# A change to a kernel

A Trainium2 kernel in raw Bass. Each change is traced through the code before it is run; then its result is given, and at the end why.

## The inputs

From the reference program:

~~~python
D_MODEL = 2048
BATCH = 1
SEQ = 256
DEPTH = 1
DEC_BATCH = 8
DEC_SEQ = 16
PAST_LEN = 128
CHUNK = 64
Q_BLOCK = 128
SPARSE_Q_BLOCK = CHUNK
MLA_HEADS = D_MODEL // 256
MLA_NOPE = 128
MLA_ROPE = 64
MLA_V = 128
KV_LORA = 512
DSA_HEADS = D_MODEL // 256
DSA_HEAD_DIM = 128
IDX_HEADS = 16
IDX_DIM = 64
TOPK_MAX = 256
N_BUCKETS = 32
MAX_DISTANCE = 128
ROPE_THETA = 10000.0
EPS = 1e-6
WIDTH_A = MLA_HEADS * MLA_V
WIDTH_B = DSA_HEADS * DSA_HEAD_DIM
MIX_WIDTH = WIDTH_A + WIDTH_B
IN_SPLITS = (MLA_HEADS * (MLA_NOPE + MLA_ROPE), KV_LORA, MLA_ROPE, WIDTH_A,
             WIDTH_B, WIDTH_B, WIDTH_B, IDX_HEADS * IDX_DIM, IDX_DIM, IDX_HEADS, WIDTH_B)
IN_WIDTH = sum(IN_SPLITS)
kernel_name = "hybrid_mla_dsa_streaming_step"
_drawn_inputs = setup_inputs
def setup_inputs(seed: int = 0) -> dict:
    key = jax.random.key(seed)
    ks = jax.random.split(key, 24)
    nrm = lambda k, shape, s=1.0: jax.random.normal(k, shape, jnp.float32) * s
    return {
        "x_prompt": nrm(ks[0], (BATCH, SEQ, D_MODEL)),
        "x_sample": nrm(ks[1], (DEC_BATCH, DEC_SEQ, D_MODEL)),
        "cache_mla_ckv": nrm(ks[2], (DEPTH, DEC_BATCH, PAST_LEN, KV_LORA)),
        "cache_mla_krope": nrm(ks[3], (DEPTH, DEC_BATCH, PAST_LEN, MLA_ROPE)),
        "cache_dsa_k": nrm(ks[4], (DEPTH, DEC_BATCH, PAST_LEN, DSA_HEADS, DSA_HEAD_DIM)),
        "cache_dsa_v": nrm(ks[5], (DEPTH, DEC_BATCH, PAST_LEN, DSA_HEADS, DSA_HEAD_DIM)),
        "cache_idx_k": nrm(ks[6], (DEPTH, DEC_BATCH, PAST_LEN, IDX_DIM)),
        "c_prompt": nrm(ks[7], (BATCH, D_MODEL)),
        "c_sample": nrm(ks[8], (DEC_BATCH, D_MODEL)),
        "w_ada": nrm(ks[9], (DEPTH, D_MODEL, 3 * D_MODEL), 0.5 * D_MODEL ** -0.5),
        "b_ada": nrm(ks[10], (DEPTH, 3 * D_MODEL), 0.02),
        "ln_gain": 1.0 + nrm(ks[11], (DEPTH, D_MODEL), 0.02),
        "w_in": nrm(ks[12], (DEPTH, D_MODEL, IN_WIDTH), D_MODEL ** -0.5),
        "mla_kv_gain": 1.0 + nrm(ks[13], (DEPTH, KV_LORA), 0.02),
        "w_uk": nrm(ks[14], (DEPTH, MLA_HEADS, MLA_NOPE, KV_LORA), KV_LORA ** -0.5),
        "w_uv": nrm(ks[15], (DEPTH, MLA_HEADS, MLA_V, KV_LORA), KV_LORA ** -0.5),
        "rel_bias": nrm(ks[16], (N_BUCKETS, DSA_HEADS), 0.5),
        "out_gain_a": 1.0 + nrm(ks[17], (DEPTH, WIDTH_A), 0.02),
        "out_gain_b": 1.0 + nrm(ks[18], (DEPTH, WIDTH_B), 0.02),
        "w_out": nrm(ks[19], (DEPTH, MIX_WIDTH, D_MODEL), MIX_WIDTH ** -0.5),
        "final_gain": 1.0 + nrm(ks[20], (D_MODEL,), 0.02),
    }
def setup_inputs(seed=0):
    import zlib
    import numpy as np
    out = dict(_drawn_inputs(seed))
    spreads = {}
    factors = {'mla_kv_gain': 7.98,
     'out_gain_a': 156.158,
     'out_gain_b': 162.162,
     'final_gain': 23.331,
     'cache_mla_ckv': 8.0,
     'cache_mla_krope': 8.0}
    for name, (base, spread) in spreads.items():
        noise = np.random.default_rng([zlib.crc32(name.encode()), seed]).standard_normal(out[name].shape)
        drawn = base * np.exp(spread * noise) if base else spread * noise
        out[name] = __import__('jax').numpy.asarray(drawn.astype(out[name].dtype))
    for name, factor in factors.items():
        out[name] = (out[name] * factor).astype(out[name].dtype)
    return out
~~~

## The kernel

This version passes the check below. Parts that the changes do not touch are left out, as marked.

~~~python
from contextlib import ExitStack
import numpy as np
import concourse.bass as bass
from concourse import mybir
F32 = mybir.dt.float32
F32R = mybir.dt.float32r
ALU = mybir.AluOpType
ACT = mybir.ActivationFunctionType
AX = mybir.AxisListType
P = 128
D = 2048
KT = D // P
NT = 3
TOK = NT * P
SEQ, DB, DS, PAST = 256, 8, 16, 128
HEADS, HD, ROPE, LORA = 8, 128, 64, 512
CB = LORA // P
IH, IE = 16, 64
NKEY = PAST + DS
# ... lines 20 to 26 left out
MLA_SCALE = float(HD + ROPE) ** -0.5
# ... lines 28 to 32 left out
RAW, ARAW, SPLIT = 8, 8, 4
# ... lines 34 to 78 left out
    slots, before, counts, last = [], [], [0, 0], {}
# ... lines 80 to 93 left out
        at = order.index(u)
# ... lines 95 to 123 left out
    out, before, ring = [], [], 0
# ... lines 125 to 141 left out
        before.append([sum(x.count(b) for x in out) for b in mine])
# ... lines 143 to 153 left out
def plan():
    rows = [[] for _ in UNITS]
    def put(u, *steps):
        rows[u] += steps
# ... lines 158 to 187 left out
    run(u + 2, "qrT", 2)
    put(u + 4, ("qrsT", 0))
# ... lines 190 to 195 left out
    run(u + HEADS + 1, "vm", 4)
    u = max(u + HEADS + 5, LAST_UNIT["qn", 3] + 1)
    for h in range(HEADS + 2):
        for kind, lag in (("mp", 0), ("mt", 1), ("mv", 2)):
# ... lines 200 to 211 left out
    for n in range(DB + 3):
        if n == 1 or 3 <= n < DB + 2:
            put(u + n, ("sp", max(n - 2, 0)))
        if n >= 3:
            put(u + n, ("so", n - 3))
        if n == 0 or 2 <= n <= DB:
# ... lines 218 to 223 stand in the diff
            put(u + n + (n > 0), ("ld_cn", n))
        if n + 3 < DB:
            put(u + n + (n > 0), ("ld_ck", n + 3))
    u += DB + 3
    run(u, "oa", 2)
    put(u + 1, ("ld_kic", 0), ("ld_skew", 0))
    put(u + 4, ("wsel", 0))
    u += 2
    assert u <= LAST_UNIT["qi", 0]
    run(u, "osq", 8)
    put(u + 8, ("ysq", 0))
    put(u + 6, ("kic", 0))
# ... lines 236 to 243 left out
    for n, v in enumerate((dense("qi", 0, 0), dense("qi", 1, 0), dense("qi", 1, 1), dense("qi", 2, 0),
                           dense("qi", 3, 0), dense("qi", 3, 1))):
        rows[v].insert(0, ("ip", n))
# ... lines 247 to 373 left out
def program(nc, i, o, ctx):
# ... lines 375 to 385 left out
    w_lo = nc.alloc_sbuf_tensor_at("w_lo", [P, RAW, UCOL], F32R, offset=raw_at)
# ... lines 387 to 389 left out
    eye_gains = fixed("eye", [P, P + 64])
    eye, gcol = eye_gains[:, 0:P], eye_gains[:, P:P + 64]
    comb = fixed("comb", [P, DB, NKEY])
# ... lines 393 to 398 left out
    hankel_s = fixed("hankel_s", [P, NKEY])
# ... lines 400 to 404 left out
    def at(name, kib, shape, dt=F32):
        off = u0 + int(kib * 1024)
        assert off + 4 * int(np.prod(shape[1:])) <= 229344, name
        return nc.alloc_sbuf_tensor_at(name, shape, dt, offset=off)
# ... lines 409 to 418 left out
    kvg = at("kvg", 84, [P, LORA])
    ckvn = at("ckvn", 46, [P, NT, LORA])
# ... lines 421 to 427 left out
    sqj = at("sqj", 70, [P, LORA])
    qnT = at("qnT", 16, [P, HEADS, TOK])
    qrT = at("qrT", 28, [P, 4, SEQ])
    qrsT = at("qrsT", 33, [P, DB, HEADS, DS])
# ... lines 432 to 435 left out
    vm = at("vm", 54, [P, 2, HEADS * HD])
    wuk = at("wuk", 62, [P, 2, LORA])
    wukT = at("wukT", 66, [P, 2, CB, HD])
    probs = at("probs", 70, [P, 2, 3 * P])
    probsT = at("probsT", 73, [P, 2, 3 * P])
    stage = at("stage", 76, [P, NT, 512])
    o_aT = at("o_aT", 82, [P, HEADS, TOK])
# ... lines 443 to 449 stand in the diff
    q_iT = at("q_iT", 16, [P, HEADS, SEQ])
    q_isT = at("q_isT", 24, [P, DB, HEADS, DS])
    idx = at("idx", 33, [P, NT, SEQ])
    work = at("work", 36, [P, NT, SEQ])
    nsel = at("nsel", 39, [P, NT, SEQ])
    mx8 = at("mx8", 42, [P, 8])
    rl = [at("rl0", 58, [P, 512]), at("rl1", 42.25, [P, 512])]
    rls = at("rls", 70, [P, 4, 2, NKEY])
    osq = at("osq", 62, [P, 2, TOK])
# ... lines 459 to 464 left out
    osqs = [osq, at("osq_b", 42, [P, 2, TOK])]
# ... lines 466 to 474 left out
    kcT = [at("kcT0", 28, [P, HEADS, NKEY]), at("kcT1", 61.5, [P, HEADS, NKEY])]
# ... lines 476 to 489 left out
    bank = {n: nc.alloc_psum_tensor(f"bank{n}", [P, 512], F32) for n in "STO"}
# ... lines 491 to 493 left out
    nsel_d = nc.dram_tensor("mask_scratch", [P, NKEY], F32).ap()
    wi_d = nc.dram_tensor("wi_scratch", [P, IH], F32).ap()
    gate_d = nc.dram_tensor("ada_gate_scratch", [9, D], F32).ap()
    g_d = nc.dram_tensor("gate_scratch", [16, P, TOK], F32).ap()
    sems = {}
    def sem(name):
# ... lines 500 to 506 stand in the diff
    free = {b: sem(f"bank_{b}_free") for b in "STO"}
    def raw_of(u):
        slot = SLOT[u]
        return raw[:, slot, :] if slot < RAW else araw[(slot - RAW) // 4][:, (slot - RAW) % 4, :]
    def unit_view(t, slot, kind, per):
# ... lines 512 to 521 left out
    out_rows = {
        "y": (o["y_p"][0].rearrange("(t p) d -> p t d", p=P), o["y_s"].rearrange("b t d -> (b t) d")),
        "ckv": (o["ckv_p"][0, 0].rearrange("(t p) d -> p t d", p=P), o["ckv_s"][0].rearrange("b t d -> (b t) d")),
# ... lines 525 to 534 left out
    def filled(eng, kind, n, b=None):
        b = b or STEP_BANKS[kind][-1]
        eng.wait_ge(full[b], USES[kind, n, b] + 1)
# ... lines 538 to 542 left out
        for b, before in zip(BANKS[c], BEFORE[c]):
# ... lines 544 to 552 left out
    def _(sp):
        def x_load(t):
            sp.dma_start(x_sb[:, t, :], x_rows[0][:, t] if t < 2 else x_rows[1]).then_inc(sem(f"x_in{t}"), 16)
        x_load(0)
        sp.dma_start(c_cols[:], i["c_turned"]).then_inc(sem("c_in"), 16)
        sp.dma_start(eye_gains[:], i["eye_gains"]).then_inc(sem("eye_in"), 16)
        x_load(1)
        x_load(2)
        for u in LOADS:
# ... lines 562 to 564 left out
            if kind == "ada":
                second = UNITS.index((c, k + 1))
                if SLOT_BEFORE[second] is not None:
                    sp.wait_ge(unit_used, SLOT_BEFORE[second] + 1)
                sp.dma_start(araw[(slot - RAW) // 4][:, (slot - RAW) % 4:(slot - RAW) % 4 + 2, :],
                             i["ada_pairs"][j, k // 2].rearrange("p (n w) -> p n w", n=2)).then_inc(raw_loaded[slot], 16)
                continue
            if SLOT_BEFORE[u] is not None:
                sp.wait_ge(unit_used, SLOT_BEFORE[u] + 1)
            w = per * unit_cols(kind)
            sp.dma_start(raw_of(u)[:, 0:w], i["units"][PLAIN_OF[u], :, 0:w]).then_inc(raw_loaded[slot], 16)
        for t in range(NT):
            rows = out_rows["y"][0][:, t] if t < 2 else out_rows["y"][1]
            for name, cols in (("y_lo", slice(0, D // 2)), ("y_hi", slice(D // 2, D))):
                if t == NT - 1 and name == "y_lo":
                    continue
                sp.wait_ge(sem(name), t + 1)
                sp.dma_start(rows[:, cols], res[:, t, cols]).then_inc(sem("y_out"), 16)
        sp.wait_ge(sem("y_out"), 16 * 2 * NT)
    @block.gpsimd
    def _(pool):
        pool.memset(ones[:], 1.0).then_inc(sem("ones_set"), 1)
        def load(dst, src, name):
            pool.dma_start(dst, src).then_inc(sem(name), 16)
# ... lines 589 to 605 left out
        def ld_skew(_):
            pool.wait_ge(sem("skew_out"), 16)
            for h in range(HEADS):
                load(hankel_s[DS * h:DS * (h + 1), :],
                     bass.AP(skew_d.tensor, h * P * NDELTA + P - 1, [[NDELTA - 1, DS], [1, NKEY]]), "hankel_s_in")
        def ld_mask(_):
            pool.wait_ge(sem("nsel_ready"), NT)
            load(nsel_d, nsel[:, 2, 0:NKEY], "mask_out")
            pool.wait_ge(sem("mask_out"), 16)
            for h in range(HEADS):
                load(comb[DS * h:DS * (h + 1), :, :],
                     bass.AP(nsel_d.tensor, 0, [[NKEY, DS], [DS * NKEY, DB], [1, NKEY]]), "comb_in")
# ... lines 618 to 632 left out
        def ld_kvg(_):
            filled(pool, "xT", 5)
            filled(pool, "xS", 5)
            load(kvg[:], bass.AP(i["mla_kv_gain"].tensor, 0, [[0, P], [1, LORA]]), "kvg_in")
# ... lines 637 to 639 left out
        def ld_ukT(h):
            if h == 0:
                filled(pool, "qrsT", 0)
# ... lines 643 to 649 left out
        def ld_krc(_):
            filled(pool, "mp", HEADS - 1)
            load(krcT[0:ROPE, :, 0:P], i["krope_t"], "krcT_in")
        def ld_ckT(b):
            if b == 0:
                filled(pool, "ql", HEADS - 1)
            if b >= 3:
                filled(pool, "ss", b - 3)
            load(ckvcT[:, b % 3, :, 0:P], i["ckv_t"][b], f"ckvcT_in{b % 3}")
        def ld_ck(b):
            if b == 0:
                pool.wait_ge(sem("ckv_out"), 32)
            if b >= 4:
                filled(pool, "so", b - 4)
            load(ckvc[:, b % 4, :], i["cache_mla_ckv"][0, b], f"ckvc_in{b % 4}")
        def ld_cn(b):
            if b == 0:
# ... lines 667 to 673 stand in the diff
                load(kicT[IE * n:IE * (n + 1), :, 0:P], i["idx_k_t"], "kicT_in")
            pool.memset(wsel[:], 0.0).then_inc(sem("wsel_zero"), 1)
        def ld_g(n):
            if n == 0:
                filled(pool, "oa", 1)
            if GL <= n < 8:
# ... lines 680 to 725 left out
        def yh(n):
# ... lines 727 to 730 left out
            nc.gpsimd.tensor_tensor(hT_lo[:, n, :], src[:, n % 8, :], hT_hi[:, n, :].bitcast(F32),
                                    ALU.subtract).then_inc(sem("hT_ready"), 1)
# ... lines 733 to 751 left out
        for u, (c, k) in enumerate(UNITS):
            kind, j = CHUNKS[c][:2]
            if last_unit(u) and (kind, j) in staged_count:
                moved(pool, kind, j)
                if kind in ("kb", "vb"):
                    cols = slice(512 * j, 512 * (j + 1))
                    pool.dma_start(out_rows[kind][0][:, :, cols], stage[:, 0:2, :]).then_inc(staged_out, 16)
                    pool.dma_start(out_rows[kind][1][:, cols], stage[:, 2, :]).then_inc(staged_out, 16)
# ... lines 760 to 771 left out
    def _(act):
# ... lines 773 to 778 left out
        def copy(out, in_, scale=1.0, func=ACT.Copy, **kw):
            return nc.scalar.activation(out, in_, func, scale=scale, **kw)
        def split(u):
# ... lines 782 to 786 left out
            act.wait_ge(raw_loaded[SLOT[u]], landed[u])
# ... lines 788 to 792 left out
            copy(high(u)[:, 0:w], raw_of(u)[:, 0:w]).then_inc(hi_ready, 1)
# ... lines 794 to 827 left out
        def bias(n):
            filled(act, "bias", n, "O")
            copy(biasv[0:HEADS, :], bank["O"][0:HEADS, :]).then_inc(free["O"], 1)
# ... lines 831 to 839 left out
        def h(m):
# ... lines 841 to 844 left out
            for kt in (2 * m, 2 * m + 1):
                ins = nc.scalar.activation(xsT[:, kt, 0:SEQ], xsT[:, kt, 0:SEQ], ACT.Identity,
                                           scale=modT[:, 1, kt, 0:1], bias=modT[:, 0, kt, 0:1])
            link(ins)
            act.wait_ge(sem("h_ready"), m + 1)
            copy(hT_hi[:, pair, :], xsT[:, pair, :]).then_inc(sem("hT_hi_ready"), 2)
# ... lines 851 to 859 left out
        def ckT(t):
            filled(act, "ckT", t, "T")
            copy(ckvT[:, :, P * t:P * (t + 1)],
                 bank["T"][:].rearrange("p (k q) -> p k q", q=P)).then_inc(free["T"], 1)
        def kiT_(t):
# ... lines 865 to 867 left out
            for a in range(2):
                r = slice(ROPE * a, ROPE * (a + 1))
                copy(krT[a][r, P * t:P * (t + 1)], bank["S"][r, 0:P])
            copy(kiT[:, P * t:P * (t + 1)], bank["S"][:, P:2 * P]).then_inc(free["S"], 1)
        def qrT_(t):
            filled(act, "qrT", t, "T")
            copy(qrT[:, :, P * t:P * (t + 1)], bank["T"][:].rearrange("p (k q) -> p k q", q=P),
                 scale=MLA_SCALE).then_inc(free["T"], 1)
        def qrsT_(n):
            for g, b in enumerate("TO"):
                filled(act, "qrsT", n, b)
                for hh in range(4):
                    ins = copy(qrsT[0:ROPE, :, 4 * g + hh, :],
                               bank[b][0:ROPE, P * hh:P * (hh + 1)].rearrange("p (b t) -> p b t", t=DS),
                               scale=MLA_SCALE)
                ins.then_inc(free[b], 1)
        def vm_(n):
            filled(act, "vm", n, "O")
            copy(vm[:, n // 2, 512 * (n % 2):512 * (n % 2 + 1)], bank["O"][:]).then_inc(free["O"], 1)
        def expo(e, parts, src=None):
            for p0, w, s0 in parts:
                ins = nc.scalar.activation(probs[:, e, p0:p0 + w], probs[:, e, p0:p0 + w] if src is None else src,
# ... lines 890 to 895 left out
        def mp(h_):
            prompt_exp(h_, "mp")
        def dp(h_):
            prompt_exp(h_, "dp")
        def prompt_T(kind, h_):
            filled(act, kind, h_, "T")
            copy(probsT[:, h_ % 2, :], bank["T"][:, 0:3 * P]).then_inc(free["T"], 1)
        def mt(h_):
            prompt_T("mt", h_)
        def dt(h_):
            prompt_T("dt", h_)
        def sample_exp(kind, b):
            act.wait_ge(sem(kind + "_max"), b + 1)
            e = b % 2
            expo(e, [(0, NKEY, 0)], bank["S"][:, 0:NKEY]).then_inc(free["S"], 1)
        def ss(b):
            sample_exp("ss", b)
        def ds(b):
            act.wait_ge(sem("ds_max"), b + 1)
            expo(b % 2, [(0, NKEY, 0)]).then_inc(sem("ds_exp"), 1)
# ... lines 916 to 922 stand in the diff
            for n in range(2):
                ins = copy(pnew[n][:, :, DS * b:DS * (b + 1)],
                           bank["T"][:, 2 * P + 64 * n:2 * P + 64 * (n + 1)].rearrange("p (h t) -> p h t", t=DS))
            ins.then_inc(free["T"], 1)
        def dso(b):
            filled(act, "dso", b, "O")
            if b:
                filled(act, "dsoT", b - 1)
            copy(dsoS[:], bank["O"][:, 0:2 * P]).then_inc(free["O"], 1)
        def osq_(n):
            src = o_aT if n < 8 else o_bT
            if n == 0:
                emptied(act, "oa", 1)
# ... lines 936 to 943 left out
        def ysq(g):
            filled(act, "ysq", g)
            nc.scalar.activation(rstds[g][:], bank["O"][:, 0:TOK], ACT.Sqrt, scale=1.0 / (HEADS * HD),
# ... lines 947 to 951 left out
        def yh(n):
# ... lines 953 to 956 left out
            copy(hT_hi[:, n, :], src[:, n % 8, :]).then_inc(sem("hT_hi_ready"), 1)
        def ip(n):
            if n:
                act.wait_ge(sem("ip_sum"), n)
            for a, b in enumerate("ST"):
                filled(act, "ip", n, b)
                nc.scalar.activation(rl[a][:], bank[b][:], ACT.Relu).then_inc(free[b], 1)
        def is_(n):
# ... lines 965 to 968 left out
            for a, name in enumerate("ST"):
                filled(act, "is", n, name)
                nc.scalar.activation(rls[:, n % 4, a, :], bank[name][:, 0:NKEY], ACT.Relu).then_inc(free[name], 1)
        def kl(t):
            filled(act, "kl", t, "T")
            copy(kT[:, 0:4, P * t:P * (t + 1)],
# ... lines 975 to 981 stand in the diff
        def y_lo(t):
            act.wait_ge(sem("frstd"), t + 1)
            copy(res[:, t, 0:D // 2], res[:, t, 0:D // 2], scale=stat[:, 48 + t:49 + t]).then_inc(sem("y_lo"), 1)
        act.wait_ge(sem("stat_set"), 1)
        copy(stat[:, 63:64], stat[:, 61:62], func=ACT.Silu)
        act.wait_ge(sem("c_in"), 16)
        act.wait_ge(sem("cs_zero"), 1)
        copy(cs[:, :, 1:9].rearrange("p k j -> p j k"), c_cols[:, 0:P].rearrange("p (j k) -> p j k", k=KT),
             func=ACT.Silu)
        copy(cs[:, :, 0], c_cols[:, P:P + KT], func=ACT.Silu).then_inc(sem("cs_ready"), 1)
        copy(stat[:, 62:63], stat[:, 61:62], func=ACT.Sqrt)
        for u in range(LEAD):
            split(u)
        for u, (c, k) in enumerate(UNITS):
# ... lines 996 to 1002 left out
            if last_unit(u) and CHUNKS[c][0] == "wo":
                j = CHUNKS[c][1]
                for t in range(NT):
# ... lines 1006 to 1013 left out
                    if j == 2 and t == NT - 1:
                        copy(stat[:, 63:64], stat[:, 62:63], func=ACT.Sqrt)
                    if j == 3:
# ... lines 1017 to 1019 left out
                        nc.scalar.activation(stat[:, 56 + t:57 + t], ssq_y[:, t, col:col + 1], ACT.Sqrt, scale=1.0 / D,
# ... lines 1021 to 1025 left out
    def _(dve):
# ... lines 1027 to 1032 left out
        V = nc.vector
        def split(u):
# ... lines 1035 to 1041 left out
            V.tensor_tensor(w_lo[:, SLOT[u], 0:w], raw_of(u)[:, 0:w], high(u)[:, 0:w].bitcast(F32),
                            ALU.subtract).then_inc(lo_ready, 1)
# ... lines 1044 to 1048 left out
        def xr(_):
# ... lines 1050 to 1052 left out
            V.tensor_scalar(stat[:, 8:11], stat[:, 8:11], 1.0 / D, EPS, ALU.mult, ALU.add).then_inc(sem("xms"), 1)
# ... lines 1054 to 1056 left out
            for t in range(NT):
                V.tensor_scalar(xdiag[:, t, :], eye[:], stat[:, 12 + t:13 + t], None,
                                ALU.mult).then_inc(sem("xs_ready"), 1)
        def rb(n):
            filled(dve, "rb", n)
            V.tensor_copy(rbc[:], bank["S"][:, 0:TOK]).then_inc(free["S"], 1)
        def turned(kind, n, b, i):
# ... lines 1064 to 1066 left out
            V.tensor_tensor(xsT[:, 4 * g:4 * g + 4, P * t:P * (t + 1)], bank[b][:].rearrange("p (k q) -> p k q", q=P),
                            rbc[:, P * t:P * (t + 1)].unsqueeze(1).broadcast_to([P, 4, P]),
                            ALU.mult).then_inc(free[b], 1)
# ... lines 1070 to 1073 left out
        def modT_(n):
# ... lines 1075 to 1083 left out
            V.scalar_tensor_tensor(out=part[:, 1], in0=part[:, 1], scalar=1.0, in1=gcol[:, MQ * n:MQ * (n + 1)]
                                   .unsqueeze(2).broadcast_to([P, MQ, 9]), op0=ALU.add,
                                   op1=ALU.mult).then_inc(sem("mod_ready"), 1)
        def h(m):
# ... lines 1088 to 1091 left out
            for a, op in ((1, ALU.mult), (0, ALU.add)):
                cols = modT[:, a, 2 * m:2 * m + 2, 1:9].unsqueeze(3).broadcast_to([P, 2, DB, DS])
# ... lines 1094 to 1097 left out
        def hl(m):
            pair = slice(2 * m, 2 * m + 2)
            dve.wait_ge(sem("hT_hi_ready"), 2 * m + 2)
            V.tensor_tensor(hT_lo[:, pair, :], xsT[:, pair, :], hT_hi[:, pair, :].bitcast(F32),
                            ALU.subtract).then_inc(sem("hT_ready"), 2)
        def ckn(_):
            dve.wait_ge(sem("csq"), NT)
            V.tensor_scalar(stat[:, 20:23], stat[:, 16:19], 1.0 / LORA, EPS, ALU.mult, ALU.add).then_inc(sem("cms"), 1)
# ... lines 1106 to 1108 left out
            for t in range(NT):
                V.scalar_tensor_tensor(out=ckvn[:, t, :], in0=ckvn[:, t, :], scalar=stat[:, 24 + t:25 + t],
                                       in1=kvg[:], op0=ALU.mult, op1=ALU.mult).then_inc(sem("ckvn_ready"), 1)
# ... lines 1112 to 1124 left out
        def rk(_):
# ... lines 1126 to 1131 left out
            V.memset(qrsT[ROPE:P].rearrange("p b h t -> p (b h t)"), 0.0).then_inc(sem("krT_zero"), 1)
# ... lines 1133 to 1136 left out
            V.tensor_scalar(wis[:], misc[:, :, 128:144], IDX_SCALE, None, ALU.mult).then_inc(sem("rk_ready"), 1)
        def rq(t):
            bc = [cossin[:, n, t].unsqueeze(1).broadcast_to([P, HEADS, 32]) for n in range(2)]
# ... lines 1140 to 1144 left out
        def prompt_max(kind, h_, mask, between=None):
            filled(dve, kind, h_, "S")
            e = h_ % 2
            for p0, w, s0 in ((0, P, 0), (P, 2 * P, 1)):
                ins = V.tensor_tensor_reduce(probs[:, e, p0:p0 + w], bank["S"][:, p0:p0 + w], mask(p0, w), 1.0,
# ... lines 1150 to 1152 left out
            V.tensor_scalar(stat[:, 32 + 2 * e:34 + 2 * e], stat[:, 40 + 2 * e:42 + 2 * e], -1.0, None,
                            ALU.mult).then_inc(sem(kind + "_max"), 1)
# ... lines 1155 to 1158 left out
            for p0, w, s0 in ((0, P, 0), (P, 2 * P, 1)):
                ins = V.tensor_scalar(probs[:, e, p0:p0 + w], probs[:, e, p0:p0 + w],
                                      stat[:, 44 + 2 * e + s0:45 + 2 * e + s0], None, ALU.mult)
            ins.then_inc(sem(kind + "_probs"), 1)
        def mp(h_):
            prompt_max("mp", h_, lambda p0, w: negmask[:, p0:p0 + w])
# ... lines 1165 to 1175 left out
        def comb_(_):
            dve.wait_ge(sem("comb_in"), 16 * HEADS)
            dve.wait_ge(sem("hankel_s_in"), 16 * HEADS)
            link(V.tensor_tensor(comb[:], comb[:], hankel_s[:].unsqueeze(1).broadcast_to([P, DB, NKEY]), ALU.add))
# ... lines 1180 to 1182 left out
        def dv(h_):
            filled(dve, "dv", h_, "O")
            V.tensor_copy(o_bT[:, h_, 0:SEQ], bank["O"][:, 0:SEQ]).then_inc(free["O"], 1)
        def ql(h_):
            filled(dve, "ql", h_, "O")
            V.tensor_copy(qlT[:, :, :, DS * h_:DS * (h_ + 1)],
# ... lines 1189 to 1195 stand in the diff
            if b == 0:
                V.memset(cnew[:].rearrange("p e c -> p (e c)"), 0.0).then_inc(sem("cnew_zero"), 1)
            if b >= 3:
                filled(dve, "ss", b - 3)
            V.tensor_copy(ckvcT[:, b % 3, :, P:NKEY],
                          ckvT[:, :, SEQ + DS * b:SEQ + DS * (b + 1)]).then_inc(sem("st_new"), 1)
        def sample_max(kind, b):
            filled(dve, kind, b, "S")
            e = b % 2
            if kind == "ss":
                V.tensor_reduce(stat[:, 32 + 2 * e:33 + 2 * e], bank["S"][:, 0:NKEY], AX.X, ALU.max,
                                negate=True).then_inc(sem("ss_max"), 1)
                dve.wait_ge(free["S"], USES["ss", b, "S"] + 1)
            else:
                V.tensor_tensor_reduce(probs[:, e, 0:NKEY], bank["S"][:, 0:NKEY], comb[:, b, :], 1.0, -BIG, ALU.add,
                                       ALU.max, stat[:, 40 + 2 * e:41 + 2 * e]).then_inc(free["S"], 1)
                dve.wait_ge(free["S"], USES["ds", b, "S"] + 1)
                V.tensor_scalar(stat[:, 32 + 2 * e:33 + 2 * e], stat[:, 40 + 2 * e:41 + 2 * e], -1.0, None,
                                ALU.mult).then_inc(sem("ds_max"), 1)
                dve.wait_ge(sem("ds_exp"), b + 1)
# ... lines 1216 to 1222 stand in the diff
                V.tensor_scalar(znew[:, b, DS * b:DS * (b + 1)], probs[:, e, P:NKEY], scale, None,
                                ALU.mult).then_inc(sem("ds_probs"), 1)
        def ss(b):
# ... lines 1226 to 1231 stand in the diff
        def oa(n):
            filled(dve, "oa", n, "O")
            V.tensor_copy(o_aT[:, 4 * n:4 * n + 4, SEQ:TOK],
                          bank["O"][:].rearrange("p (h q) -> p h q", q=P)).then_inc(free["O"], 1)
        def osq_(n):
            dve.wait_ge(sem("osq_ready"), n + 1)
# ... lines 1238 to 1241 left out
        def ysq(g):
            emptied(dve, "ysq", g)
            link(V.reciprocal(rstds[g][:], rstds[g][:]))
        def y(n):
            src = o_aT if n < 8 else o_bT
            blk = src[:, n % 8, :]
            link(V.scalar_tensor_tensor(out=blk, in0=blk, scalar=gcol[:, KT + n:KT + n + 1], in1=rstds[n // 8][:],
                                        op0=ALU.mult, op1=ALU.mult))
            dve.wait_ge(sem("gl_silu"), n + 1)
            V.tensor_tensor(blk, blk, gate_slot(n)[0], ALU.mult).then_inc(sem("y_done"), 1)
        def yh(n):
# ... lines 1253 to 1256 left out
            V.tensor_tensor(hT_lo[:, n, :], o_bT[:, n % 8, :], hT_hi[:, n, :].bitcast(F32),
                            ALU.subtract).then_inc(sem("hT_ready"), 1)
        def wsel_(_):
            dve.wait_ge(sem("wsel_zero"), 1)
            dve.wait_ge(sem("wcol_in"), 16 * HEADS)
            for b in range(DB):
                for a in range(2):
                    ins = V.tensor_scalar(wsel[:, b, a, DS * (b % 2):DS * (b % 2 + 1)], diag[:], wcol[:, b, a:a + 1],
                                          None, ALU.mult)
            ins.then_inc(sem("wsel_ready"), 1)
        def kic_(_):
            V.tensor_copy(kicT[:, :, P:NKEY],
                          kiT[:, SEQ:TOK].rearrange("p (b t) -> p b t", t=DS)).then_inc(sem("kic_new"), 1)
        def ip(n):
# ... lines 1271 to 1275 left out
            for a, b in enumerate("ST"):
                emptied(dve, "ip", n, b)
                for q in range(per):
                    g = g0 + a + 2 * q
                    ins = V.scalar_tensor_tensor(out=idx[:, t, 0:w], in0=rl[a][:, w * q:w * (q + 1)],
                                                 scalar=wis[:, t, g:g + 1], in1=idx[:, t, 0:w],
                                                 op0=ALU.mult, op1=ALU.add)
# ... lines 1283 to 1286 left out
        def iacc(g):
            if g == 1:
                filled(dve, "iacc", g, "O")
                link(V.memset(idx[:, 2, NKEY:NKEY + PAD_S], BIG))
                V.tensor_copy(idx[:, 2, 0:NKEY], bank["O"][:, 0:NKEY]).then_inc(free["O"], 1)
                emptied(dve, "iacc", g)
        def tk(n):
            t, r0, nr = ROUNDS[n]
            w = {0: P, 1: SEQ, 2: NKEY + PAD_S}[t]
# ... lines 1296 to 1300 left out
            if r0 + nr == total:
                V.tensor_scalar(nsel[:, t, 0:w], dst[:, t, 0:w], -2.0e38, NEG, ALU.is_ge,
                                ALU.mult).then_inc(sem("nsel_ready"), 1)
# ... lines 1304 to 1312 left out
        def ks(b):
# ... lines 1314 to 1320 left out
            V.tensor_copy(kcT[b % 2][:, :, P:NKEY], kT[:, :, SEQ + DS * b:SEQ + DS * (b + 1)]).then_inc(sem("ks_new"), 1)
# ... lines 1322 to 1326 left out
                ins = V.tensor_copy(dst[:, m], own)
            ins.then_inc(free["S"], 1)
        def dsn(n):
            emptied(dve, "dsoT", DB - 1)
            filled(dve, "dsn", n)
            out = o_bT[:, 4 * n:4 * n + 4, SEQ:TOK]
# ... lines 1333 to 1339 stand in the diff
        V.memset(stat[:, 62:63], EPS).then_inc(sem("stat_set"), 1)
        V.memset(cs[:], 0.0).then_inc(sem("cs_zero"), 1)
        def last_norm(t):
            dve.wait_ge(sem("frms"), t + 1)
            rstd = stat[:, 48 + t:49 + t]
            V.reciprocal(rstd, stat[:, 56 + t:57 + t]).then_inc(sem("frstd"), 1)
            dve.wait_ge(sem("frstd"), t + 1)
            V.scalar_tensor_tensor(out=res[:, t, 1536:D], in0=res[:, t, 1536:D], scalar=rstd, in1=fgain[:, 1536:D],
                                   op0=ALU.mult, op1=ALU.mult)
            V.tensor_scalar(res[:, t, D // 2:1536], res[:, t, D // 2:1536], rstd, None,
                            ALU.mult).then_inc(sem("y_hi"), 1)
        def last_tile(u, b):
            t = NT - 1
            for half in range(2):
# ... lines 1354 to 1360 left out
                V.tensor_tensor(own, src[:, 256 * half:256 * (half + 1)], gateB[:, 1, c0:c0 + 256],
                                ALU.mult).then_inc(sem("half_scaled"), 1)
# ... lines 1363 to 1365 left out
                if half == 0:
                    dve.wait_ge(sem("fsq"), 4 * NT)
                    V.scalar_tensor_tensor(out=stat[:, 54:55], in0=ssq_y[:, t, 3:4], scalar=1.0 / D,
                                           in1=stat[:, 54:55], op0=ALU.mult, op1=ALU.add).then_inc(sem("fms"), 1)
# ... lines 1370 to 1372 left out
        for u, (c, k) in enumerate(UNITS):
# ... lines 1374 to 1385 left out
            if kind == "wo":
                cols = slice(512 * j, 512 * (j + 1))
# ... lines 1388 to 1391 left out
                for t, b in enumerate(BANKS[c]):
# ... lines 1393 to 1399 left out
                    V.tensor_tensor(gtmp[:, t, :], ps[b][:], gateB[:, t // 2, cols],
                                    ALU.mult).then_inc(proj_free[b], 1)
# ... lines 1402 to 1417 left out
    def _(pe):
        mm, tr = nc.tensor.matmul, nc.tensor.transpose
# ... lines 1420 to 1423 left out
        def products(u):
# ... lines 1425 to 1444 left out
            if kind in WHOLE:
                pe.wait_ge(raw_loaded[SLOT[own_load(u)]], landed[own_load(u)])
                clear(0)
                for g in range(4):
                    if kind == "ada":
                        cols = raw_of(u).rearrange("p (a n) -> p a n", a=2)[:, :, P * g:P * (g + 1)]
                    else:
                        cols = raw_of(u)[:, 256 * g:256 * (g + 1)]
# ... lines 1453 to 1474 left out
            else:
                for blk in range(2):
                    cols = slice(P * blk, P * (blk + 1))
# ... lines 1478 to 1506 left out
        def bias(n):
            pe.wait_ge(sem("small_in"), 32)
            mm(take("bias", n, "O")[0:HEADS, :], relb[0:32, :], onehot[0:32, :], start=True,
               stop=True).then_inc(full["O"], 1)
# ... lines 1511 to 1513 left out
        def rb(n):
            pe.wait_ge(sem("xs_ready"), NT)
            mm(take("rb", n, "S")[:, 0:TOK], ones[:], xdiag[:].rearrange("p t q -> p (t q)"), start=True,
               stop=True).then_inc(full["S"], 1)
        def turn(kind, n, b, i):
# ... lines 1519 to 1523 left out
            ins.then_inc(full[b], 1)
# ... lines 1525 to 1528 left out
        def modT_(n):
# ... lines 1530 to 1533 left out
            ins.then_inc(full["O"], 1)
        def ckT(t):
# ... lines 1536 to 1541 left out
            ins.then_inc(full["T"], 1)
        def kiT_(t):
# ... lines 1544 to 1546 left out
            tr(out[:, P:2 * P], kid[:, t].rearrange("p a e -> p (a e)"), eye[:]).then_inc(full["S"], 1)
        def qrT_(t):
# ... lines 1549 to 1552 left out
            ins.then_inc(full["T"], 1)
        def qrsT_(n):
            pe.wait_ge(sem("rq_ready"), NT)
            for g, b in enumerate("TO"):
# ... lines 1557 to 1559 left out
                ins.then_inc(full[b], 1)
        def kn(h_):
# ... lines 1562 to 1567 left out
            ins.then_inc(full["O"], 1)
        def vm_(n):
            out = take("vm", n, "O")
# ... lines 1571 to 1573 left out
            for q in range(CB):
                ins = mm(out[:], ckvT[:, q, P * t:P * (t + 1)], wuvT[:, q, 512 * g:512 * (g + 1)], start=q == 0,
                         stop=q == CB - 1)
            ins.then_inc(full["O"], 1)
        def prompt_T(kind, scores, h_):
            pe.wait_ge(sem(scores + "_probs"), h_ + 1)
            out = take(kind, h_, "T")
            for q in range(3):
                ins = tr(out[:, P * q:P * (q + 1)], probs[:, h_ % 2, P * q:P * (q + 1)], eye[:])
            ins.then_inc(full["T"], 1)
        def prompt_values(kind, probs_kind, h_, v):
            pe.wait_ge(free["T"], USES[probs_kind, h_, "T"] + 1)
            out = take(kind, h_, "O")
            cols = slice(HD * h_, HD * (h_ + 1))
            mm(out[:, 0:SEQ], v[:, 0, cols], probsT[:, h_ % 2, 0:SEQ], start=True, stop=False)
            mm(out[:, P:SEQ], v[:, 1, cols], probsT[:, h_ % 2, SEQ:3 * P], start=False,
               stop=True).then_inc(full["O"], 1)
        def mp(h_):
            if h_ == 0:
                for j in range(4):
                    moved(pe, "qn", j)
                pe.wait_ge(free["O"], USES["vm", 3, "O"] + 1)
            out = take("mp", h_, "S")
            for t, c0, w in ((0, 0, P), (1, P, 2 * P)):
                rows = slice(P * t, P * (t + 1))
                mm(out[:, c0:c0 + w], qnT[:, h_, rows], knT[:, h_, 0:w], start=True, stop=False)
                ins = mm(out[:, c0:c0 + w], qrT[:, h_ // 2, rows], krT[h_ % 2][:, 0:w], start=False, stop=True)
            ins.then_inc(full["S"], 1)
        def mt(h_):
            prompt_T("mt", "mp", h_)
        def mv(h_):
            prompt_values("mv", "mt", h_, vm)
        def ql(h_):
            pe.wait_ge(sem(f"wuk_in{h_ % 2}"), 16 * (h_ // 2 + 1))
            out = take("ql", h_, "O")
            for q in range(CB):
                ins = mm(out[:, P * q:P * (q + 1)], wuk[:, h_ % 2, P * q:P * (q + 1)], qnT[:, h_, SEQ:TOK], start=True,
                         stop=True)
            ins.then_inc(full["O"], 1)
        def ss(b):
# ... lines 1614 to 1619 left out
            out = take("ss", b, "S")
            for q in range(CB):
                mm(out[:, 0:NKEY], qlT[:, q, b, :], ckvcT[:, b % 3, q, :], start=q == 0, stop=False)
            mm(out[:, 0:NKEY], qrsT[:, b].rearrange("p h t -> p (h t)"), krcT[:, b, :], start=False,
               stop=True).then_inc(full["S"], 1)
        def sp(b):
# ... lines 1626 to 1641 stand in the diff
            for q4 in range(4):
                h_ = 4 * n + q4
                for q in range(CB):
                    ins = mm(out[:, P * q4:P * (q4 + 1)], wuvT[:, q, HD * h_:HD * (h_ + 1)],
                             qlT[:, q, :, DS * h_:DS * (h_ + 1)], start=q == 0, stop=q == CB - 1)
            ins.then_inc(full["O"], 1)
        def ysq(g):
            pe.wait_ge(sem("sq_summed"), 7 * (g + 1))
            mm(take("ysq", g, "O")[:, 0:TOK], ones[:], ysums[g][:], start=True, stop=True).then_inc(full["O"], 1)
        def ip(n):
            t, g0, per, chunk = INDEX_PARTS[n]
            moved(pe, "qi", chunk)
            outs = [take("ip", n, b) for b in "ST"]
            w = SEQ if t else P
            for q in range(per):
                for a, b in enumerate("ST"):
                    r = slice(IE * a, IE * (a + 1))
                    ins = mm(outs[a][:, w * q:w * (q + 1)], q_iT[r, g0 // 2 + q, P * t:P * (t + 1)], kiT[r, 0:w],
                             start=True, stop=True)
                    if q == per - 1:
                        ins.then_inc(full[b], 1)
        def is_(n):
# ... lines 1664 to 1669 left out
            for a, name in enumerate("ST"):
                r = slice(IE * a, IE * (a + 1))
                mm(outs[a][:, 0:NKEY], q_isT[r, b].rearrange("p h t -> p (h t)"), kicT[r, b, :],
                   start=True, stop=True).then_inc(full[name], 1)
        def iacc(g):
# ... lines 1675 to 1679 left out
            for a in range(2):
                for n in range(4):
                    rows = slice(2 * DS * n, 2 * DS * (n + 1))
                    ins = mm(bank["O"][rows, 0:NKEY], wsel[:, 2 * n + g, a, :], rls[:, n, a, :], start=g == a == 0,
                             stop=g == a == 1)
            ins.then_inc(full["O"] if g else sem("iacc_pe"), 1)
        def kl(t):
            pe.wait_ge(sem(f"kload_in{t % 2}"), 16 * (t // 2 + 1))
            for g, b in enumerate("TO"):
                out = take("kl", t, b)
                for q in range(4):
                    h_ = 4 * g + q
                    ins = tr(out[:, P * q:P * (q + 1)], kload[:, t % 2, HD * h_:HD * (h_ + 1)], eye[:])
                ins.then_inc(full[b], 1)
        def dp(h_):
# ... lines 1695 to 1702 left out
            ins.then_inc(full["S"], 1)
# ... lines 1704 to 1709 left out
        def ds(b):
# ... lines 1711 to 1720 left out
            ins.then_inc(full["S"], 1)
        def dsp(b):
# ... lines 1723 to 1725 left out
            tr(out[:, 2 * P:3 * P], znew[:, b, :], eye[:]).then_inc(full["T"], 1)
        def dso(b):
# ... lines 1728 to 1731 left out
            for m in range(2):
                for g in range(4):
                    r, cols = slice(32 * g, 32 * (g + 1)), slice(HD * (2 * g + m), HD * (2 * g + m + 1))
                    ins = mm(out[r, P * m:P * (m + 1)], probsT[:, b % 2, r], vc[:, cols], start=True, stop=True)
            ins.then_inc(full["O"], 1)
        def dsoT(b):
# ... lines 1738 to 1741 left out
            ins.then_inc(full["S"], 1)
        def dsn(n):
# ... lines 1744 to 1750 left out
            ins.then_inc(full["O"], 1)
# ... lines 1752 to 1790 left out
    arrays, ins, outs = {}, {}, {}
    for name in _INS:
        arrays[f"in_{name}"] = _np.ascontiguousarray(inputs[name])
        ins[name] = None
# ... lines 1795 to 1797 left out
        ins[name] = None
    for name in ins:
        a = arrays[f"in_{name}"]
        ins[name] = nc.dram_tensor(f"in_{name}", a.shape, mybir.dt.from_np(a.dtype), kind="ExternalInput").ap()
# ... lines 1802 to 1806 left out
~~~

## The check

Each version is built for the chip and then run in the instruction-level simulator with its race detector on. The run must end, and the outputs must be finite and agree with the reference within bounds. A version can fail by a data race, a semaphore race, a deadlock, NaN or inf, wrong values, a read of memory that it has not written, or a refusal by the build. The simulator fills memory that was never written with NaN and refuses most reads of bytes that still belong to an earlier tile. The race detector takes semaphore waits and drains, with what follows from them, as order. Queue order serves between TensorE's matmuls and transposes, except in the row-tile case below; on another engine it does not order a compute instruction's write after an earlier compute instruction's read, whatever the distance. It also counts as data races, when nothing orders them, two engines on one PSUM bank and 32-partition quadrant, reads included; two matmuls from different row tiles of one tiling mode into one bank and quadrant; and two Pool instructions in which different Q7 cores both read or both write the same 16 partitions, the cores being counted from each operand's start partition. A wait on an engine's compute instruction covers its earlier compute instructions. Most reads of SBUF or PSUM bytes last written under another tensor's name are refused, padding included.

## Change 1, to the kernel above

~~~diff
--- before.py
+++ after.py
@@ -218,6 +218,8 @@
             put(u + n, ("ss", max(n - 1, 0)))
         if 1 <= n < DB:
             put(u + n, ("st", n))
+        if 2 <= n < DB + 2:
+            put(u + n, ("cnx", n - 2))
         if n + 2 < DB:
             put(u + n + (n > 0), ("ld_ckT", n + 2))
         if n < DB:
@@ -443,7 +445,8 @@
     krcT = at("krcT", 28, [P, DB, NKEY])
     qlT = at("qlT", 46, [P, CB, DB, P])
     ckvc = at("ckvc", 16, [P, 4, LORA])
-    cnew = at("cnew", 24, [P, 2, LORA])
+    cnew, cnew_r = at("cnew", 24, [P, 2, LORA]), at("cnew_r", 94, [P, LORA], F32R)
+    pnew_r = at("pnew_r", 96, [P, 2, P], F32R)
     ckvcT = at("ckvcT", 62, [P, 3, CB, NKEY])
     wsel = at("wsel", 0, [P, DB, 2, 2 * DS])
     kicT = at("kicT", 28, [P, DB, NKEY])
@@ -500,7 +503,7 @@
         if name not in sems:
             sems[name] = ctx.enter_context(nc.semaphore(name))
         return sems[name]
-    raw_loaded = [sem(f"raw_loaded{n}") for n in range(RAW + ARAW)]
+    raw_loaded = [sem(f"raw_loaded{n}") if n < RAW or n % 2 == 0 else None for n in range(RAW + ARAW)]
     hi_ready, lo_ready, unit_used = sem("hi_ready"), sem("lo_ready"), sem("unit_used")
     proj_free = [sem(f"proj_free{n}") for n in range(NPB + 3)]
     full = {b: sem(f"bank_{b}_full") for b in "STO"}
@@ -667,7 +670,8 @@
                 pool.wait_ge(sem("cnew_zero"), 1)
             if b >= 2:
                 filled(pool, "so", b - 2)
-            load(cnew[0:DS, b % 2, :], o["ckv_s"][0, b], f"cnew_in{b % 2}")
+            for g in range(3):
+                load(cnew[32 * g:32 * g + DS, b % 2, :], o["ckv_s"][0, b], f"cnew_in{b % 2}")
         def ld_kic(_):
             filled(pool, "oa", 1)
             for n in range(2):
@@ -916,7 +920,12 @@
         def sp(b):
             filled(act, "sp", b, "S")
             copy(probsT[:, b % 2, 0:P], bank["S"][:, P:2 * P])
-            copy(probsT[0:DS, b % 2, P:2 * P], bank["S"][0:DS, 2 * P:3 * P]).then_inc(free["S"], 1)
+            copy(pnew_r[:, b % 2, :], bank["S"][:, 2 * P:3 * P]).then_inc(sem("pnew_hi"), 1)
+        def cnx(b):
+            act.wait_ge(sem(f"cnew_in{b % 2}"), 48 * (b // 2 + 1))
+            if b:
+                filled(act, "so", b - 1)
+            copy(cnew_r[:], cnew[:, b % 2, :]).then_inc(sem("cnew_rounded"), 1)
         def dsp(b):
             filled(act, "dsp", b, "T")
             copy(probsT[:, b % 2, 0:P], bank["T"][:, P:2 * P])
@@ -975,7 +984,7 @@
                  bank["T"][:].rearrange("p (h s) -> p h s", s=P)).then_inc(free["T"], 1)
         steps = {"bias": bias, "xsq": xsq, "xr": xr, "h": h, "ckn": ckn, "ckT": ckT,
                  "kiT": kiT_,
-                 "qrT": qrT_, "qrsT": qrsT_, "vm": vm_, "mp": mp, "mt": mt, "ss": ss, "sp": sp,
+                 "qrT": qrT_, "qrsT": qrsT_, "vm": vm_, "mp": mp, "mt": mt, "ss": ss, "sp": sp, "cnx": cnx,
                  "osq": osq_, "ysq": ysq, "y": y, "yh": yh, "ip": ip, "is": is_, "kl": kl, "dp": dp,
                  "dt": dt,
                  "ds": ds, "dsp": dsp, "dso": dso}
@@ -1189,7 +1198,7 @@
                           bank["O"][:].rearrange("p (k b t) -> p k b t", k=CB, t=DS)).then_inc(free["O"], 1)
         def krc_(_):
             V.memset(krcT[ROPE:P].rearrange("p b s -> p (b s)"), 0.0)
-            V.memset(probsT[:, :, P:2 * P], 0.0)
+            V.memset(probs[:, :, 2 * P:3 * P], 0.0)
             V.tensor_copy(krcT[0:ROPE, :, P:NKEY],
                           krT[0][0:ROPE, SEQ:TOK].rearrange("p (b t) -> p b t", t=DS)).then_inc(sem("krc_new"), 1)
         def st(b):
@@ -1216,7 +1225,9 @@
             link(V.reciprocal(stat[:, 44 + 2 * e:45 + 2 * e], stat[:, 36 + 2 * e:37 + 2 * e]))
             scale = stat[:, 44 + 2 * e:45 + 2 * e]
             if kind == "ss":
-                V.tensor_scalar(probs[:, e, 0:NKEY], probs[:, e, 0:NKEY], scale, None,
+                V.tensor_scalar(probs[:, e, 2 * P:2 * P + 96].rearrange("p (g s) -> p g s", s=32)[:, :, 0:DS],
+                                probs[:, e, P:NKEY].unsqueeze(1).broadcast_to([P, 3, DS]), scale, None, ALU.mult)
+                V.tensor_scalar(probs[:, e, 0:P], probs[:, e, 0:P], scale, None,
                                 ALU.mult).then_inc(sem("ss_probs"), 1)
             else:
                 V.tensor_scalar(probs[:, e, 0:P], probs[:, e, 0:P], scale, None, ALU.mult)
@@ -1226,6 +1237,14 @@
             sample_max("ss", b)
         def ds(b):
             sample_max("ds", b)
+        def sp(b):
+            dve.wait_ge(sem("pnew_hi"), b + 1)
+            low = pnew_r[32:64, b % 2, :]
+            V.tensor_tensor(low, bank["S"][32:64, 2 * P:3 * P], low.bitcast(F32), ALU.subtract).then_inc(free["S"], 1)
+        def cnx(b):
+            dve.wait_ge(sem("cnew_rounded"), b + 1)
+            V.tensor_tensor(cnew_r[64:P, :], cnew[64:P, b % 2, :], cnew_r[64:P, :].bitcast(F32),
+                            ALU.subtract).then_inc(sem("cnew_split"), 1)
         def so(b):
             filled(dve, "so", b, "O")
             V.tensor_copy(qlT[:, :, b, :], bank["O"][:].rearrange("p (k q) -> p k q", k=CB)).then_inc(free["O"], 1)
@@ -1333,7 +1352,7 @@
             V.tensor_tensor(out, out, bank["O"][:].rearrange("p (h q) -> p h q", q=P), ALU.add).then_inc(free["O"], 1)
         steps = {"h": h, "hl": hl, "dsn": dsn, "xsq": xsq, "xr": xr, "rb": rb, "xT": xT, "xS": xS, "modT": modT_, "ckn": ckn, "rk": rk, "rq": rq,
                  "kn": kn, "mp": mp, "dp": dp, "mv": mv, "dv": dv, "ql": ql, "krc": krc_, "st": st, "ss": ss, "ds": ds,
-                 "so": so, "oa": oa, "osq": osq_, "ysq": ysq, "y": y, "yh": yh, "wsel": wsel_, "kic": kic_, "ip": ip,
+                 "sp": sp, "cnx": cnx, "so": so, "oa": oa, "osq": osq_, "ysq": ysq, "y": y, "yh": yh, "wsel": wsel_, "kic": kic_, "ip": ip,
                  "iacc": iacc,
                  "tk": tk, "comb": comb_, "kl": kl, "kz": kz, "ks": ks, "dsoT": dsoT}
         link(V.memset(stat[:], 0.0))
@@ -1626,16 +1645,16 @@
             pe.wait_ge(sem("ss_probs"), b + 1)
             out = take("sp", b, "S")
             tr(out[:, P:2 * P], probs[:, b % 2, 0:P], eye[:])
-            tr(out[0:DS, 2 * P:3 * P], probs[:, b % 2, P:NKEY], eye[:]).then_inc(full["S"], 1)
+            tr(out[:, 2 * P:3 * P], probs[:, b % 2, 2 * P:3 * P], eye[:]).then_inc(full["S"], 1)
         def so(b):
             pe.wait_ge(free["S"], USES["sp", b, "S"] + 1)
             pe.wait_ge(sem(f"ckvc_in{b % 4}"), 16 * (b // 4 + 1))
-            pe.wait_ge(sem(f"cnew_in{b % 2}"), 16 * (b // 2 + 1))
+            pe.wait_ge(sem("cnew_split"), b + 1)
             out = take("so", b, "O")
             for q in range(CB):
                 cols = slice(P * q, P * (q + 1))
                 mm(out[:, cols], ckvc[:, b % 4, cols], probsT[:, b % 2, 0:P], start=True, stop=False)
-                ins = mm(out[:, cols], cnew[:, b % 2, cols], probsT[:, b % 2, P:2 * P], start=False, stop=True)
+                ins = mm(out[:, cols], cnew_r[:, cols], pnew_r[:, b % 2, :], start=False, stop=True)
             ins.then_inc(full["O"], 1)
         def oa(n):
             out = take("oa", n, "O")
~~~

### Trace

1. Hunks in order.
- plan: adds step `cnx`, n-2, at rows u+2 to u+9.
- SBUF: new `cnew_r` [P, 512] F32R at 94 KiB, `pnew_r` [P, 2, P] F32R at 96 KiB.
- `raw_loaded`: odd ARAW slots get None.
- Pool `ld_cn`: three DMAs into `cnew` rows 0, 32, 64, so 48 on `cnew_in` per load.
- ACT `sp`: copies bank S columns 256:384 on all partitions into `pnew_r`, increments `pnew_hi` instead of `free["S"]`. New ACT `cnx` writes `cnew_r`.
- DVE `krc_`: the memset moves from `probsT[:, :, P:2P]` to `probs[:, :, 2P:3P]`.
- DVE `sample_max`: the new-key probabilities go three times into `probs[:, e, 256:352]`.
- New DVE `sp` (reads bank S, frees it) and `cnx` (`cnew_split`).
- PE `sp`: full 128-column transpose. PE `so`: waits on `cnew_split`, uses `cnew_r` and `pnew_r`.

2. Space. `cnew_r` covers 94 to 96 KiB (2048 bytes), `pnew_r` 96 to 97 KiB (1024 bytes); they abut without overlap. `u0` is left out, so the assert against 229344 cannot be summed, and other tensors at 94 KiB may stand in omitted lines. The printed tensors end lower: `o_aT` at 82 KiB holds 8 × 384 × 4 = 12288 bytes and ends at exactly 94 KiB.

3. `raw_loaded`. The ada load takes two slots in one DMA and increments `raw_loaded[slot]` of the first; PE waits on `SLOT[own_load(u)]`. With pairs starting at even slots 8, 10, 12, 14, no None is used. The slot table is left out. Four semaphores go, three come (`pnew_hi`, `cnew_rounded`, `cnew_split`).

4. Plan rows, DB = 8. `ss(b)` stands at u, u+2, ..., u+8; `sp(b)` at u+1, u+3, ..., u+9; `cnx(b)` at u+b+2; `so(b)` at u+b+3; `ld_cn(b)` at u, u+2, ..., u+8. Is there a cycle? ACT `cnx(b)` waits on `so(b-1)`, in the same row u+b+2 but put earlier; PE `so(b-1)` needs `cnew_split` ≥ b from row u+b+1 and the free of `sp(b-1)` from row u+b+1. `ld_cn(b)` waits on `so(b-2)` at row u+b+1, whose needs lie earlier. `ld_cn(0)` waits on `cnew_zero` from `st(0)`, whose place is left out. No cycle follows from the printed lines.

5. `cnew_in` counts. b=0 and b=1 wait 48, b=2 waits 96, b=7 waits 48 × 4 = 192. The three DMAs write disjoint rows and the wait takes all of them. Can load b+2 add counts before the wait for b? `filled(pool, "so", b)` precedes it, `so(b)` waits `cnew_split` ≥ b+1, which follows ACT `cnx(b)`. The same chain orders the overwrite of `cnew[:, b % 2]` after both `cnx(b)` reads. Rows 16:32, 48:64, 80:128 hold the zeros of the `cnew` memset.

6. `cnew_r`, single buffer. ACT `cnx(b)` writes after `filled(act, "so", b - 1)`, so PE's read is over; the DVE write of b-1 precedes that `so`. DVE reads what ACT wrote behind `cnew_rounded`. Both DVE inputs start at partition 64 and span 64 partitions.

7. Bank S in `sp`. ACT reads first, `pnew_hi` comes from its last copy, DVE then reads partitions 32:64 and increments `free["S"]` once, so the USES count holds. `so(b)` waits on that free and is thereby behind `pnew_r` and `probsT`. ACT's next bank S read, `ss`, is behind PE's `take`. `pnew_r[:, e]` is rewritten in `sp(b)` at row u+b+2, behind `full["S"]` of PE `sp(b)`, which follows `so(b-2)` from row u+b+1 in TensorE order. The DVE subtract has one PSUM input and an SBUF input, both at partition 32.

8. Values. Rows 0:16 give hi·hi, rows 32:48 give p_lo·c_hi, rows 64:80 give p_hi·c_lo; rows 80:128 of `cnew_r` are 0 − 0. The sum is the product less the lo·lo term. `pnew_r` rows between blocks come from the zeroed `probs` columns 272:288, 304:320, 336:384.

9. The moved memset. `V.memset(probs[:, :, 2P:3P], 0.0)` carries no wait and writes bytes that the prompt phase used: DVE `mp` writes `probs[:, e, 128:384]`, ACT `expo` updates it, PE `prompt_T` reads `probs[:, h_ % 2, 256:384]` for q = 2. What orders the memset after `mt(6)` and `mt(7)`? The old target `probsT[:, :, P:2P]` was read by `prompt_values` (`probsT[:, h_ % 2, 0:SEQ]`) in `mv(7)`, so a preceding DVE wait on `mv(7)` or a later PE instruction was needed; `mv(7)` waits on the free of `mt(7)`, so such a wait covers the transposes too. The place of `krc` in the plan is left out. DVE's own earlier scaling of `probs` is covered through `mp_probs`, which `mt` awaited.

10. Is the memset ordered before its readers and later writers? It is followed by the `krcT` copy that increments `krc_new`; a wait on it covers earlier DVE instructions. PE `ss` reads `krcT`, with its waits left out. DVE `sample_max` writes `probs[:, e, 256:352]` after `filled(dve, "ss", b, "S")`, and PE `sp` follows `ss` in TensorE order.

11. The two scalings in `sample_max`. The first reads `probs[:, e, 128:144]` and writes 256:352; the second works in place on 0:128; the regions are disjoint. Both read `scale` after the linked reciprocal. `ss_probs` on the second covers the first. Is the write ordered after PE `sp(b-2)` read those columns? DVE waits on `full["S"]` for `ss(b)` at row u+b+1; `sp(b-2)` stands at row u+b or earlier on TensorE. ACT's `expo` rewrite of 128:144 for b+2 follows `ss_max` b+3 from a later DVE instruction, which covers the read.

12. Later use of `probsT[:, :, P:2P]`. It keeps finite prompt data through `so`, which no longer reads it. `dsp` writes 0:P and `dso` reads columns below 128; `dt` rewrites all 384 columns.

13. PE operands. The transpose reads 128 columns and writes 128 partitions. The group in `so` mixes an fp32 matmul with `start=True` and an fp32r matmul with `start=False`, both operands F32R, both written under F32R names, same partitions and columns. Each group closes before the next start. On a builder rule for mixed groups or for fp32r with 128 columns, the Trainium skill does not say.

14. Weighing. No fault follows from the printed lines. The riskiest new access is the DVE read of bank S in `sp`, closed by `dve.wait_ge(sem("pnew_hi"), b + 1)` with the free moved onto it; next is the unwaited `probs` memset, which depends on the omitted position of `krc`. Space and fp32r handling remain possible build faults. The version is expected to pass.

Verdict before the run: it passes the check (chance of passing: 72 in 100).

### Result

The version passed the check. It also gave the right result on a Trainium2 chip.

## Why change 1 passed

A near version read memory that it had not written, or went out of bounds:

~~~text
RuntimeError: Attempt to read data for sbuf tensor cnew_107 (id: 64) accessed memory that's potentially conflicting with
  - cnew_r_108 (line 410, 
~~~

From that version to this one:

~~~diff
--- before.py
+++ after.py
@@ -446,6 +446,5 @@
     qlT = at("qlT", 46, [P, CB, DB, P])
     ckvc = at("ckvc", 16, [P, 4, LORA])
-    cnew, cnew_r = at("cnew", 24, [P, 2, LORA]), at("cnew_r", 24, [P, 2, LORA], F32R)
-    cnew_hi = at("cnew_hi", 94, [P, LORA], F32R)
+    cnew, cnew_r = at("cnew", 24, [P, 2, LORA]), at("cnew_r", 94, [P, LORA], F32R)
     pnew_r = at("pnew_r", 96, [P, 2, P], F32R)
     ckvcT = at("ckvcT", 62, [P, 3, CB, NKEY])
@@ -926,7 +925,6 @@
             act.wait_ge(sem(f"cnew_in{b % 2}"), 48 * (b // 2 + 1))
             if b:
-                act.wait_ge(sem("cnew_split"), b)
-            copy(cnew_r[0:64, b % 2, :], cnew[0:64, b % 2, :])
-            copy(cnew_hi[64:P, :], cnew[64:P, b % 2, :]).then_inc(sem("cnew_rounded"), 1)
+                filled(act, "so", b - 1)
+            copy(cnew_r[:], cnew[:, b % 2, :]).then_inc(sem("cnew_rounded"), 1)
         def dsp(b):
             filled(act, "dsp", b, "T")
@@ -1246,5 +1244,5 @@
         def cnx(b):
             dve.wait_ge(sem("cnew_rounded"), b + 1)
-            V.tensor_tensor(cnew_r[64:P, b % 2, :], cnew[64:P, b % 2, :], cnew_hi[64:P, :].bitcast(F32),
+            V.tensor_tensor(cnew_r[64:P, :], cnew[64:P, b % 2, :], cnew_r[64:P, :].bitcast(F32),
                             ALU.subtract).then_inc(sem("cnew_split"), 1)
         def so(b):
@@ -1657,5 +1655,5 @@
                 cols = slice(P * q, P * (q + 1))
                 mm(out[:, cols], ckvc[:, b % 4, cols], probsT[:, b % 2, 0:P], start=True, stop=False)
-                ins = mm(out[:, cols], cnew_r[:, b % 2, cols], pnew_r[:, b % 2, :], start=False, stop=True)
+                ins = mm(out[:, cols], cnew_r[:, cols], pnew_r[:, b % 2, :], start=False, stop=True)
             ins.then_inc(full["O"], 1)
         def oa(n):
~~~

The weakest place was the new rounded copy of `cnew`. The rule comes from the check: most reads of bytes last written under another tensor's name are refused.

The near version declared `at("cnew_r", 24, [P, 2, LORA], F32R)` on the same 4096 bytes as `cnew`, then wrote them through `copy(cnew_r[0:64, b % 2, :], ...)` and the subtract into `cnew_r[64:P, b % 2, :]`. The message names `cnew_107` read against `cnew_r_108`, but no instruction. The likely read is ACT `cnx(2)`. By then `cnx(0)` has written all 128 rows of slot 0 as `cnew_r`, and the three DMAs reclaim only rows 0:16, 32:48 and 64:80 (48 rows). The other 80 still belong to `cnew_r`.

This version places `cnew_r` at 94 KiB: 2048 bytes, up to `pnew_r` at 96. Only the memset and the DMAs write `cnew`, so its zero rows keep their name.

The single buffer needs a new guard. `filled(act, "so", b - 1)` holds ACT's overwrite until PE has read it. It also covers DVE's earlier write, since `so` waits on `cnew_split`.

The near version on a chip: not run. Those 80 rows would hold rounded zeros, so the refusal is likely the checker's alone.

The trace in hindsight. One row in step 4: for b=1, `sp(b-1)` is `sp(0)`, which stands at u+1, one row before u+b+1; the absence of a cycle is unaffected. Steps 2, 5 and 6 decided it: `o_aT` ends at 94 KiB (12288 bytes from 82), the `cnew` gaps hold the memset zeros, and `filled(act, "so", b - 1)` guards the single `cnew_r`. The trace did not single out the separate address as what keeps `cnew` readable under its own name; step 14 ranked bank S first. Steps 2, 3, 4, 9 and 10 rested on left-out lines: `u0`, the slot table, the places of `st(0)` and `krc`, the waits of `ss`. The pass settles the space, the None semaphores, the order of the `probs` memset, and step 13's mixed fp32 and F32R group, which also ran right on the chip.

To carry over. When a change adds an F32R copy of a buffer that later DMAs refill only in part, compare the two offsets, and check that every row read under the old name was last written under that name. If the copy is single-buffered, find the wait that puts its overwrite after the matmul that reads it.
